# Expert phase: the first tail's row transposes and their copy out of PSUM moved from the prologue into expert 0

A Trainium2 kernel in raw Bass, reviewed for correctness before it was run.

## The reference

~~~python
import math
import jax, jax.numpy as jnp
from jax import lax
import numpy as np
D_MODEL = 1024
BATCH = 1
SEQ = 2048
DEPTH = 1
DEC_BATCH = 8
DEC_SEQ = 1
PAST_LEN = 16384
PAGE_SIZE = 128
D_MIX = D_MODEL
W_A = D_MIX // 2
H_A = 4
DH_A = W_A // H_A
W_B = D_MIX - W_A
G_B = 4
DG_B = W_B // G_B
CHUNK_B = 128
MLSTM_CHUNK = 128
CONV_W = 4
QK_W = 2 * W_A
D_IN = QK_W + 2 * W_A + 2 * H_A + 2 * W_B
SPLIT_POINTS = (QK_W, QK_W + W_A, QK_W + 2 * W_A, QK_W + 2 * W_A + H_A, QK_W + 2 * W_A + 2 * H_A, QK_W + 2 * W_A + 2 * H_A + W_B)
N_GROUPS = 4
EXPERTS_PER_GROUP = 8
N_EXPERTS = N_GROUPS * EXPERTS_PER_GROUP
TOP_K_IN_GROUP = 2
D_FF_EXPERT = D_MODEL // 2
MOE_BLOCK = 128
PLE_DIM = 256
EPS = 1e-6
kernel_name = 'hymba_mlstm_chunkmlp_hmoe_step'
def rmsnorm(x, g):
    xf = x.astype(jnp.float32)
    y = xf * lax.rsqrt(jnp.mean(xf * xf, axis=-1, keepdims=True) + EPS)
    return (y * g.astype(jnp.float32)).astype(x.dtype)
def _mlstm_chunk_step(carry, chunk):
    C, n, m = carry
    q, k, v, ig, lf = chunk
    L = q.shape[2]
    b = jnp.cumsum(lf, axis=-1)
    causal = jnp.tril(jnp.ones((L, L), dtype=bool))
    d_log = jnp.where(causal, b[..., :, None] - b[..., None, :] + ig[..., None, :], -jnp.inf)
    inter = b + m[..., None]
    m_t = jnp.maximum(inter, jnp.max(d_log, axis=-1))
    s = jnp.einsum('bhtd,bhsd->bhts', q, k) * jnp.exp(d_log - m_t[..., None])
    w_inter = jnp.exp(inter - m_t)
    num = w_inter[..., None] * jnp.einsum('bhvd,bhtd->bhtv', C, q) + jnp.einsum('bhts,bhsv->bhtv', s, v)
    nq = w_inter * jnp.einsum('bhd,bhtd->bht', n, q) + jnp.sum(s, axis=-1)
    h = num / jnp.maximum(jnp.abs(nq), jnp.exp(-m_t))[..., None]
    m_new = m_t[..., -1]
    w_state = jnp.exp(b[..., -1:] - b + ig - m_new[..., None])
    decay = jnp.exp(b[..., -1] + m - m_new)
    C_new = decay[..., None, None] * C + jnp.einsum('bhs,bhsv,bhsd->bhvd', w_state, v, k)
    n_new = decay[..., None] * n + jnp.einsum('bhs,bhsd->bhd', w_state, k)
    return (C_new, n_new, m_new), h
def mlstm(q, k, v, ig, lf, C0, n0, m0):
    B, H, L, d = q.shape
    Lc = min(L, MLSTM_CHUNK)
    nC = L // Lc
    def to_chunks(a):
        return jnp.moveaxis(a.reshape((B, H, nC, Lc) + a.shape[3:]), 2, 0)
    (C, n, m), hs = lax.scan(_mlstm_chunk_step, (C0, n0, m0),
                             (to_chunks(q), to_chunks(k), to_chunks(v), to_chunks(ig), to_chunks(lf)))
    h = jnp.moveaxis(hs, 0, 2).reshape(B, H, L, d)
    return h, (C, n, m)
def chunk_mlp(u, v, w_s_l, b_s_l, vn_g):
    B, L, _ = v.shape
    Lc = min(L, CHUNK_B)
    nC = L // Lc
    vn = rmsnorm(jax.nn.gelu(v).reshape(B, L, G_B, DG_B), vn_g.reshape(G_B, DG_B))
    w = w_s_l[:, :Lc, :Lc] * jnp.tril(jnp.ones((Lc, Lc), dtype=w_s_l.dtype))
    z = jnp.einsum('gts,bnsgc->bntgc', w, vn.reshape(B, nC, Lc, G_B, DG_B)) + b_s_l[:, :Lc].T[:, :, None]
    out = jax.nn.gelu(u) * z.reshape(B, L, W_B)
    return out, vn.reshape(B, L, W_B)
def parallel_mixer(xn, conv_buf, C0, n0, m0, w_in_l, conv_w_l, conv_b_l, b_i, b_f, hn_g, vn_g, w_s_l, b_s_l, w_out_l):
    B, L, _ = xn.shape
    qk_pre, v_a, o_a, ig, fg, u_b, v_b = jnp.split(xn @ w_in_l, SPLIT_POINTS, axis=-1)
    xp = jnp.concatenate([conv_buf.astype(qk_pre.dtype), qk_pre], axis=1)
    qk = conv_b_l
    for j in range(CONV_W):
        qk = qk + xp[:, j:j + L] * conv_w_l[j]
    qk = jax.nn.silu(qk)
    new_conv = xp[:, L:]
    q, k = jnp.split(qk, 2, axis=-1)
    def heads(a):
        return a.reshape(B, L, H_A, DH_A).transpose(0, 2, 1, 3).astype(jnp.float32)
    ig_h = (ig + b_i).astype(jnp.float32).transpose(0, 2, 1)
    lf_h = jax.nn.log_sigmoid((fg + b_f).astype(jnp.float32)).transpose(0, 2, 1)
    h_a, (C, n, m) = mlstm(heads(q), heads(k) * (DH_A ** -0.5), heads(v_a), ig_h, lf_h,
                           C0.astype(jnp.float32), n0.astype(jnp.float32), m0.astype(jnp.float32))
    h_a = rmsnorm(h_a, hn_g.reshape(H_A, 1, DH_A)).transpose(0, 2, 1, 3).reshape(B, L, W_A)
    h_a = h_a.astype(xn.dtype) * jax.nn.sigmoid(o_a)
    h_b, v_rows = chunk_mlp(u_b, v_b, w_s_l, b_s_l, vn_g)
    y = jnp.concatenate([h_a, h_b], axis=-1) @ w_out_l
    return y, (new_conv, C.astype(C0.dtype), n.astype(n0.dtype), m.astype(m0.dtype), v_rows)
def grouped_ffn(xf, expert_idx, weights, w1_l, w3_l, w2_l):
    T, D = xf.shape
    A = T * TOP_K_IN_GROUP
    e_flat = expert_idx.reshape(A)
    tok = jnp.repeat(jnp.arange(T, dtype=jnp.int32), TOP_K_IN_GROUP)
    w_flat = weights.reshape(A)
    order = jnp.argsort(e_flat)
    e_sorted = e_flat[order]
    counts = jnp.zeros((N_EXPERTS,), jnp.int32).at[e_flat].add(1)
    padded = (counts + MOE_BLOCK - 1) // MOE_BLOCK * MOE_BLOCK
    start = jnp.cumsum(counts) - counts
    pstart = jnp.cumsum(padded) - padded
    dest = pstart[e_sorted] + (jnp.arange(A, dtype=jnp.int32) - start[e_sorted])
    n_blocks = -(-A // MOE_BLOCK) + N_EXPERTS
    n_rows = n_blocks * MOE_BLOCK
    row_tok = jnp.full((n_rows,), T, jnp.int32).at[dest].set(tok[order])
    row_w = jnp.zeros((n_rows,), w_flat.dtype).at[dest].set(w_flat[order])
    block_expert = jnp.minimum(jnp.searchsorted(jnp.cumsum(padded), jnp.arange(n_blocks, dtype=jnp.int32) * MOE_BLOCK, side='right'), N_EXPERTS - 1)
    x_pad = jnp.concatenate([xf, jnp.zeros((1, D), xf.dtype)], axis=0)
    x_blocks = x_pad[row_tok].reshape(n_blocks, MOE_BLOCK, D)
    def expert_block(args):
        xb, e = args
        return (jax.nn.silu(xb @ w1_l[e]) * (xb @ w3_l[e])) @ w2_l[e]
    y = lax.map(expert_block, (x_blocks, block_expert)).reshape(n_rows, D)
    return jax.ops.segment_sum(y * row_w[:, None], row_tok, num_segments=T + 1)[:T]
def hier_moe(x, rg_w, rg_b, re_w, re_b, w1_l, w3_l, w2_l):
    B, L, D = x.shape
    T = B * L
    xf = x.reshape(T, D)
    g_prob = jax.nn.softmax((xf @ rg_w + rg_b).astype(jnp.float32), axis=-1)
    g_sel = jnp.argmax(g_prob, axis=-1)
    g_w = jnp.take_along_axis(g_prob, g_sel[:, None], axis=-1)
    e_logits = (xf @ re_w + re_b).astype(jnp.float32).reshape(T, N_GROUPS, EXPERTS_PER_GROUP)
    e_logits = jnp.take_along_axis(e_logits, g_sel[:, None, None], axis=1)[:, 0]
    top_v, top_i = lax.top_k(e_logits, TOP_K_IN_GROUP)
    weights = g_w * jax.nn.softmax(top_v, axis=-1)
    expert_idx = (g_sel[:, None] * EXPERTS_PER_GROUP + top_i).astype(jnp.int32)
    y = grouped_ffn(xf, expert_idx, weights.astype(x.dtype), w1_l, w3_l, w2_l)
    return y.reshape(B, L, D)
def trunk_layer(x, p, conv_buf, C0, n0, m0, lp):
    (g_mix, w_in_l, conv_w_l, conv_b_l, b_i, b_f, hn_g, vn_g, w_s_l, b_s_l, w_out_l,
     g_ffn, rg_w, rg_b, re_w, re_b, w1_l, w3_l, w2_l, w_ple_l, ple_g, w_pg) = lp
    mix, new_state = parallel_mixer(rmsnorm(x, g_mix), conv_buf, C0, n0, m0, w_in_l, conv_w_l, conv_b_l,
                                    b_i, b_f, hn_g, vn_g, w_s_l, b_s_l, w_out_l)
    h = x + mix
    h = h + hier_moe(rmsnorm(h, g_ffn), rg_w, rg_b, re_w, re_b, w1_l, w3_l, w2_l)
    h = h + jax.nn.sigmoid(h @ w_pg) * rmsnorm(p @ w_ple_l, ple_g)
    return h, new_state
def setup_inputs(seed: int = 0) -> dict:
    key = jax.random.key(seed)
    ks = iter(jax.random.split(key, 48))
    def nrm(shape, scale):
        return scale * jax.random.normal(next(ks), shape, jnp.float32)
    def gain(shape):
        return 1.0 + nrm(shape, 0.05)
    f_bias = jnp.linspace(3.0, 6.0, H_A, dtype=jnp.float32)[None, :] + nrm((DEPTH, H_A), 0.1)
    return {
        'x_prompt': nrm((BATCH, SEQ, D_MODEL), 1.0),
        'x_sample': nrm((DEC_BATCH, DEC_SEQ, D_MODEL), 1.0),
        'state_C': nrm((DEPTH, DEC_BATCH, H_A, DH_A, DH_A), 0.3),
        'state_n': nrm((DEPTH, DEC_BATCH, H_A, DH_A), 0.3),
        'state_m': jax.random.uniform(next(ks), (DEPTH, DEC_BATCH, H_A), jnp.float32, -1.0, 2.0),
        'state_conv': nrm((DEPTH, DEC_BATCH, CONV_W - 1, QK_W), 1.0),
        'p_prompt': nrm((DEPTH, BATCH, SEQ, PLE_DIM), 1.0),
        'p_sample': nrm((DEPTH, DEC_BATCH, DEC_SEQ, PLE_DIM), 1.0),
        'norm_mix_g': gain((DEPTH, D_MODEL)),
        'w_in': nrm((DEPTH, D_MODEL, D_IN), D_MODEL ** -0.5),
        'conv_w': nrm((DEPTH, CONV_W, QK_W), CONV_W ** -0.5),
        'conv_b': nrm((DEPTH, QK_W), 0.02),
        'b_igate': nrm((DEPTH, H_A), 0.1),
        'b_fgate': f_bias,
        'hnorm_g': gain((DEPTH, W_A)),
        'vnorm_g': gain((DEPTH, W_B)),
        'w_s': nrm((DEPTH, G_B, CHUNK_B, CHUNK_B), CHUNK_B ** -0.5),
        'b_s': 1.0 + nrm((DEPTH, G_B, CHUNK_B), 0.1),
        'w_out': nrm((DEPTH, D_MIX, D_MODEL), D_MIX ** -0.5),
        'norm_ffn_g': gain((DEPTH, D_MODEL)),
        'router_g_w': nrm((DEPTH, D_MODEL, N_GROUPS), D_MODEL ** -0.5),
        'router_g_b': nrm((DEPTH, N_GROUPS), 0.01),
        'router_e_w': nrm((DEPTH, D_MODEL, N_EXPERTS), D_MODEL ** -0.5),
        'router_e_b': nrm((DEPTH, N_EXPERTS), 0.01),
        'w1': nrm((DEPTH, N_EXPERTS, D_MODEL, D_FF_EXPERT), D_MODEL ** -0.5),
        'w3': nrm((DEPTH, N_EXPERTS, D_MODEL, D_FF_EXPERT), D_MODEL ** -0.5),
        'w2': nrm((DEPTH, N_EXPERTS, D_FF_EXPERT, D_MODEL), D_FF_EXPERT ** -0.5),
        'w_ple': nrm((DEPTH, PLE_DIM, D_MODEL), PLE_DIM ** -0.5),
        'ple_norm_g': gain((DEPTH, D_MODEL)),
        'w_ple_gate': nrm((DEPTH, D_MODEL, D_MODEL), D_MODEL ** -0.5),
        'final_norm_g': gain((D_MODEL,)),
    }
def reference(x_prompt, x_sample, state_C, state_n, state_m, state_conv, p_prompt, p_sample,
              norm_mix_g, w_in, conv_w, conv_b, b_igate, b_fgate, hnorm_g, vnorm_g, w_s, b_s, w_out,
              norm_ffn_g, router_g_w, router_g_b, router_e_w, router_e_b, w1, w3, w2,
              w_ple, ple_norm_g, w_ple_gate, final_norm_g):
    B = x_prompt.shape[0]
    f32 = jnp.float32
    hp = x_prompt
    hs = x_sample
    Cp, np_, mp, cbp = [], [], [], []
    Cs, ns, ms, cbs, vs = [], [], [], [], []
    for l in range(DEPTH):
        lp = (norm_mix_g[l], w_in[l], conv_w[l], conv_b[l], b_igate[l], b_fgate[l], hnorm_g[l], vnorm_g[l],
              w_s[l], b_s[l], w_out[l], norm_ffn_g[l], router_g_w[l], router_g_b[l], router_e_w[l], router_e_b[l],
              w1[l], w3[l], w2[l], w_ple[l], ple_norm_g[l], w_ple_gate[l])
        hp, (cb_p, C_p, n_p, m_p, _) = trunk_layer(
            hp, p_prompt[l], jnp.zeros((B, CONV_W - 1, QK_W), x_prompt.dtype),
            jnp.zeros((B, H_A, DH_A, DH_A), f32), jnp.zeros((B, H_A, DH_A), f32), jnp.zeros((B, H_A), f32), lp)
        hs, (cb_s, C_s, n_s, m_s, v_s) = trunk_layer(
            hs, p_sample[l], state_conv[l], state_C[l], state_n[l], state_m[l], lp)
        Cp.append(C_p); np_.append(n_p); mp.append(m_p); cbp.append(cb_p)
        Cs.append(C_s); ns.append(n_s); ms.append(m_s); cbs.append(cb_s); vs.append(v_s)
    y_prompt = rmsnorm(hp, final_norm_g)
    y_sample = rmsnorm(hs, final_norm_g)
    return (y_prompt, y_sample,
            jnp.stack(Cp), jnp.stack(np_), jnp.stack(mp), jnp.stack(cbp),
            jnp.stack(Cs), jnp.stack(ns), jnp.stack(ms), jnp.stack(cbs), jnp.stack(vs))
_drawn_inputs = setup_inputs
def setup_inputs(seed=0):
    import zlib
    import numpy as np
    out = dict(_drawn_inputs(seed))
    spreads = {}
    factors = {'router_g_b': 8.0, 'router_e_b': 4.867}
    for name, (base, spread) in spreads.items():
        noise = np.random.default_rng([zlib.crc32(name.encode()), seed]).standard_normal(out[name].shape)
        drawn = base * np.exp(spread * noise) if base else spread * noise
        out[name] = __import__('jax').numpy.asarray(drawn.astype(out[name].dtype))
    for name, factor in factors.items():
        out[name] = (out[name] * factor).astype(out[name].dtype)
    return out
~~~

## The kernel before

This version passed the check below.

Parts that the change does not touch are left out, as marked.

~~~python
from contextlib import ExitStack
import concourse.bass as bass
from concourse import mybir
F32 = mybir.dt.float32
F32R = mybir.dt.float32r
I32 = mybir.dt.int32
ALU = mybir.AluOpType
ACT = mybir.ActivationFunctionType
AX = mybir.AxisListType.X
P = 128
D = 1024
KD = D // P
SEQ = 2048
NT = SEQ // P
NS = 8
NTILE = NT + 1
H = 4
QK = 1024
DIN = 3080
C_V, C_O, C_G, C_U, C_B = 1024, 1536, 2048, 2056, 2568
CW = 4
NG, EPG = 4, 8
NE = NG * EPG
FF = 512
KF = FF // P
CAP = SEQ + P
TAIL = 32
TILES = P // TAIL
MAXT = NE + (SEQ + NS) * 2 // TAIL
SPARE = (MAXT + 1 - NE) * TAIL // NT
PLE = 256
KP = PLE // P
PARTS = 3
SLOTS = 4
PART = KD * FF
PIECE = 2 * 512
PIECES = PART // PIECE
RING = 5
DVE_CONSTS = 8
WG = H * (KD - 1) + P
EPS = 1e-6
BIG = 1e30
RH = PART // 2
GELU_A = 0.044715
GELU_C = 0.7978845608028654
KSCALE = float(P) ** -0.5
TB = NS * H
VQ = P // TB
VI = P // VQ
# ... lines 50 to 61 left out
def program(nc, a, o):
    with ExitStack() as whole:
        def sem(name):
            return whole.enter_context(nc.semaphore(name))
        def dram(name, shape, dt=F32):
            return nc.dram_tensor(name, shape, dt, kind="Internal").ap()
        def keep(name, shape, dt=F32):
            return whole.enter_context(nc.sbuf_tensor(name, shape, dt))
# ... lines 70 to 80 left out
        PS = [whole.enter_context(nc.psum_tensor(f"bank{i}", [P, 512], F32)) for i in range(8)]
# ... lines 82 to 108 left out
        with ExitStack() as body:
            w_hi.append(body.enter_context(nc.sbuf_tensor("w_hi2", [P, PART], F32R)))
            w_lo.append(body.enter_context(nc.sbuf_tensor("w_lo2", [P, PART], F32R)))
            with ExitStack() as mix_scope:
                def sb(name, shape, dt=F32):
                    return mix_scope.enter_context(nc.sbuf_tensor(name, shape, dt))
# ... lines 115 to 128 left out
                RW, RB, FS, BS = D + 512, D + 512 + KD * (NG + NE), D + 512 + (KD + 1) * (NG + NE), D + 512 + (KD + 1) * (NG + NE) + 2 * H
# ... lines 130 to 135 left out
                def own_sem(name):
                    owned.append(nc.alloc_semaphore(name=name))
# ... lines 138 to 156 left out
                W_COLS = (0, 512, C_V, C_O, C_U, C_B)
                T = [PS[0], PS[1]]
# ... lines 159 to 212 left out
                with ExitStack() as one_scope:
                    def s1(name, shape, dt=F32):
                        return one_scope.enter_context(nc.sbuf_tensor(name, shape, dt))
# ... lines 216 to 250 left out
                    A, B, SS, MS, N = PS[2], PS[3], PS[4], PS[5], [PS[6], PS[7]]
                    GATES = MS[:, 0:2 * P]
                    GATE_I, GATE_F = ([MS[at_:at_ + H, w * P:(w + 1) * P] for w in range(2)] for at_ in (0, 32))
                    GATE_I, GATE_F = ((*at_, MS[lo:lo + H, 0:P]) for at_, lo in ((GATE_I, 64), (GATE_F, 96)))
                    COLS = MS[:, 256:256 + 2 * H]
# ... lines 256 to 293 left out
                    with nc.Block() as block:
# ... lines 295 to 407 left out
                        def _(pe):
# ... lines 409 to 535 left out
                            chunks(step)(pe)
                            def tail_transposes():
                                pe.wait_ge(state_done, NT)
                                for h in range(H):
# ... lines 540 to 544 left out
                                ins.then_inc(pw_steps, 1)
                            project(pe, T[1], 1, 5 * PIECES, tail_transposes).then_inc(vb_mm, 1)
                        @block.scalar
                        def _(act):
# ... lines 549 to 677 left out
                        def _(dve):
                            TT, TS, STT = dve.tensor_tensor, dve.tensor_scalar, dve.scalar_tensor_tensor
# ... lines 680 to 943 left out
                with ExitStack() as two_scope:
                    def s2(name, shape, dt=F32):
                        return two_scope.enter_context(nc.sbuf_tensor(name, shape, dt))
# ... lines 947 to 968 left out
                    VC = VI // 8
                    CHUNKS = VI // VC
                    CPIECE = VC * P
                    dec = shared[:, 0:32 + 6 * VI + 5 * P + 3 * CPIECE]
                    G = lambda c, w=1: dec[:, c:c + w]
# ... lines 974 to 996 left out
                    A, B, SS, Q = PS[2], PS[3], PS[4], [PS[5], PS[6]]
                    LOG = PS[7][:, 0:NG + NE]
                    POS = SS[:, 0:NE]
# ... lines 1000 to 1038 left out
                    with nc.Block() as block:
# ... lines 1040 to 1337 left out
                        def _(dve):
                            TT, TS, STT = dve.tensor_tensor, dve.tensor_scalar, dve.scalar_tensor_tensor
# ... lines 1340 to 1385 left out
                            def route_1(u, r):
# ... lines 1387 to 1390 left out
                                R = lambda ap: ap[0:r]
# ... lines 1392 to 1453 left out
                            def sample_c(c):
                                rows_ = slice(c * VC, (c + 1) * VC)
                                C = d_c[c % 2]
# ... lines 1457 to 1555 left out
                        def _(pool):
# ... lines 1557 to 1586 left out
                            TT = lambda out, a0, a1, op: pool.tensor_tensor(out, a0, a1, op)
                            TS = lambda out, a0, s0, s1_, op0, op1=None: (pool.tensor_scalar(out, a0, s0, s1_, op0, op1) if op1 else
# ... lines 1589 to 1686 left out
            with ExitStack() as expert_scope:
                def eb(name, shape, dt=F32):
                    return expert_scope.enter_context(nc.sbuf_tensor(name, shape, dt))
# ... lines 1690 to 1709 left out
                UP_T, DOWN_T = H1[:, 0:2 * P], H3[:, 0:D // TILES]
                HID_T, X_T = Y[1][:, 0:P], AT[0][:, 2 * P:4 * P]
                K_OF = ((0, 1), (1, KF))
                parts_of = lambda bank, n: quarter(bank)[:, 0:K_OF[n][1] - K_OF[n][0], :]
                (xe_tp, xe_hi_ready, xe_lo_ready, h1_mm, h3_mm, tanh_done, up_done, hid_ready, hid_tp, hidT_hi_ready, hidT_lo_ready,
                 tails_done, y1_mm, y_in, y_stored, place_steps) = [sem(n) for n in (
                     "xe_tp xe_hi_ready xe_lo_ready h1_mm h3_mm tanh_done up_done hid_ready hid_tp hidT_hi_ready hidT_lo_ready "
                     "tails_done y1_mm y_in y_stored place_steps").split()]
                (t_entry, t_rows, t_xtp, t_x_in, t_up_mm, t_tanh, t_up, t_hid, t_hid_tp, t_hidT_in, t_down_mm, t_y_in, t_stored) = [sem(n) for n in (
                    "t_entry t_rows t_xtp t_x_in t_up_mm t_tanh t_up t_hid t_hid_tp t_hidT_in t_down_mm t_y_in t_stored").split()]
                def behind(e):
                    return 0 if isinstance(e, int) and e == NE - 1 else e + 1
# ... lines 1722 to 1770 left out
                with nc.Block() as block:
# ... lines 1772 to 1796 left out
                        sp_.wait_ge(spare_filled, 16 * NT)
                        sp_.wait_ge(rows_loaded, 16)
                        load(0, 0, 1)
                        sp_.wait_ge(lo_ready, 1)
                        sp_.wait_ge(w1_lo, 1)
                        load(0, 0, 2)
                        load(1, 1, 0)
                        load(1, 1, 1)
                        each_expert(sp_, expert)
                        sp_.wait_ge(tails_done, NE)
                        sp_.dma_start(w_ple, a["w_ple"][0].rearrange("(k p) n -> p k n", p=P)).then_inc(late_loaded, 16)
                        sp_.dma_start(pleg_b, a["ple_norm_g"][0, :].partition_broadcast(P)).then_inc(late_loaded, 16)
                        for b in range(2):
                            sp_.dma_start(p_in[b], p_rows[b * P:(b + 1) * P, :]).then_inc(pp_sem[b], 16)
                    @block.gpsimd
                    def _(pool):
                        def load_list(e):
                            hold(pool, rows_loaded, 16 * e)
                            pool.dma_start(entry[:, :], list_dram[bass.ds(e * CAP, P), :]).then_inc(entry_loaded, 16)
                        def gather(e):
                            hold(pool, entry_loaded, 16 * e + 16)
                            hold(pool, xe_tp, e)
                            pool.indirect_dma_start(out=rows_in[:, :], out_offset=None, in_=hn_dram[0:NT * P + NS, :],
                                                    in_offset=bass.IndirectOffsetOnAxis(ap=entry[:, 0:1], axis=0)
                                                    ).then_inc(rows_loaded, 16)
                        def gather_tail(i, at):
                            at = nc.s_assert_within(at, P, NE * CAP - TAIL, skip_runtime_bounds_check_because="a tail begins behind its expert's first rows")
                            hold(pool, t_rows, 16 * i)
                            pool.dma_start(entry_t[:, :], list_dram[bass.ds(at, TAIL), :]).then_inc(t_entry, 16)
                            hold(pool, t_entry, 16 * i + 16)
                            hold(pool, t_xtp, i)
                            pool.indirect_dma_start(out=rows_t[:, :], out_offset=None, in_=hn_dram[0:NT * P + NS, :],
                                                    in_offset=bass.IndirectOffsetOnAxis(ap=entry_t[:, 0:1], axis=0)
                                                    ).then_inc(t_rows, 16)
                        def split_w1(e, two, j):
                            cols = slice(RH, 2 * RH)
                            hold(pool, hi_ready, 6 * e + 2)
                            pool.tensor_tensor(w_lo[0][:, cols], raw_of(e, j, 0)[:, cols], w_hi[0][:, cols].bitcast(F32),
                                               ALU.subtract).then_inc(w1_lo, 1)
                        def expert(e, two, j):
                            q = behind(e)
                            if not last(e):
                                gather(e + 1)
                            first, end = span(pool, q)
                            with pool.Fori(first, end) as i:
                                left = nc.s_assert_within(end - i - 1, 0, CAP // TAIL, skip_runtime_bounds_check_because="i runs from first to end - 1")
                                more = nc.s_assert_within((left + 127) >> 7, 0, 1, skip_runtime_bounds_check_because="left is at most 68")
                                at = q * CAP + (i + 1 - first) * TAIL + P
                                if last(e):
                                    gather_tail(i + 1, at - TAIL + more * TAIL)
                                elif isinstance(e, int) and e == NE - 2:
                                    past = nc.s_assert_within(q * CAP + (end - first) * TAIL, q * CAP, NE * CAP,
                                                              skip_runtime_bounds_check_because="an expert has up to CAP rows")
                                    gather_tail(i + 1, at - (past >> (17 * more)))
                                else:
                                    rest = nc.s_assert_within(CAP - (end - first) * TAIL, 0, CAP - TAIL,
                                                              skip_runtime_bounds_check_because="an expert has up to CAP rows")
                                    gather_tail(i + 1, at + (rest >> (12 * more)))
                            if not last(e):
                                if not isinstance(e, int) or e + 2 < NE:
                                    load_list(e + 2)
                                split_w1(e + 1, *follow(two, j))
                        load_list(1)
                        pool.dma_start(entry_t[:, :], list_dram[CAP + P:CAP + P + TAIL, :]).then_inc(t_entry, 16)
                        hold(pool, t_entry, 16)
                        pool.indirect_dma_start(out=rows_t[:, :], out_offset=None, in_=hn_dram[0:NT * P + NS, :],
                                                in_offset=bass.IndirectOffsetOnAxis(ap=entry_t[:, 0:1], axis=0)).then_inc(t_rows, 16)
                        each_expert(pool, expert)
                    @block.tensor
                    def _(pe):
                        def transposes(e, n):
                            pe.wait_ge(rows_loaded, 16 * e + 16)
                            for k in range(4 * n, 4 * n + 4):
                                ins = pe.transpose(T[n][:, (k % 4) * P:(k % 4 + 1) * P], rows_in[:, k * P:(k + 1) * P], ident[:, :])
                            if n:
                                ins.then_inc(xe_tp, 1)
                        def tail_transposes():
                            for k in range(KD):
                                ins = pe.transpose(X_T[:, k * TAIL:(k + 1) * TAIL], rows_t[:, k * P:(k + 1) * P], ident[0:TAIL, 0:TAIL])
                            ins.then_inc(t_xtp, 1)
                        def first_down(k):
                            wh, wl = w_down(w_hi), w_down(w_lo)
                            pe.matmul(Y[0][:, :], hidT_hi[:, k, :], wh[:, k, 0:512], start=(k == 0), stop=False)
                            pe.matmul(Y[0][:, :], hidT_hi[:, k, :], wl[:, k, 0:512], start=False, stop=False)
                            pe.matmul(Y[0][:, :], hidT_lo[:, k, :], wh[:, k, 0:512], start=False, stop=(k == KF - 1))
                        def tail(i, e, two, j):
                            for m in range(2):
                                for c in range(2):
                                    pe.wait_ge(*tail_in(e, two, j, m, c))
                            pe.wait_ge(t_x_in, i + 1)
                            w13 = raw13[1 - j][:, :].rearrange("p (m k n) -> p m k n", m=2, k=KD)
                            for k in range(KD):
                                for q in range(TILES):
                                    ins = pe.matmul(UP_T[q * TAIL:(q + 1) * TAIL, :].rearrange("p (m n) -> p m n", m=2), xT_t[:, k, :],
                                                    w13[:, :, k, q * P:(q + 1) * P], start=(k == 0), stop=(k == KD - 1))
                            ins.then_inc(t_up_mm, 1)
                            if not isinstance(e, int) or e > 0:
                                pe.wait_ge(y_in, 2 * e)
                            for c in range(2):
                                wait_lo(pe, e, 2, c)
                            pe.wait_ge(hidT_lo_ready, 2 * e + 2)
                            first_down(0)
                            pe.wait_ge(t_rows, 16 * i + 32)
                            first_down(1)
                            tail_transposes()
                            pe.wait_ge(t_hid, i + 1)
                            pe.transpose(HID_T, hid_t[:, :], ident[:, :]).then_inc(t_hid_tp, 1)
                            first_down(2)
                            first_down(3)
                            for c in range(2):
                                pe.wait_ge(*tail_in(e, two, j, 2, c))
                            pe.wait_ge(t_y_in, i + 1)
                            pe.wait_ge(t_hidT_in, i + 1)
                            w2 = raw2[:, :].rearrange("p (k n) -> p k n", k=KF)
                            width = D // TILES
                            for k in range(KF):
                                for q in range(TILES):
                                    ins = pe.matmul(DOWN_T[q * TAIL:(q + 1) * TAIL, :], hidT_t[:, k * TAIL:(k + 1) * TAIL],
                                                    w2[:, k, q * width:(q + 1) * width], start=(k == 0), stop=(k == KF - 1))
                            ins.then_inc(t_down_mm, 1)
                        def expert(e, two, j):
                            pe.wait_ge(xe_lo_ready, 2 * e + 2)
                            for m, (bank, done) in enumerate(((H1, h1_mm), (H3, h3_mm))):
                                for c in range(2):
                                    wait_lo(pe, e, m, c)
                                wh, wl = w_up(w_hi, m), w_up(w_lo, m)
                                for k in range(KD):
                                    pe.matmul(bank[:, :], x_hi[:, k, :], wh[:, k, :], start=(k == 0), stop=False)
                                    pe.matmul(bank[:, :], x_hi[:, k, :], wl[:, k, :], start=False, stop=False)
                                    ins = pe.matmul(bank[:, :], x_lo[:, k, :], wh[:, k, :], start=False, stop=(k == KD - 1))
                                ins.then_inc(done, 1)
                            for n in range(2):
                                if not last(e):
                                    transposes(e + 1, n)
                                if n == 0:
                                    first, end = span(pe, behind(e))
                                pe.wait_ge(hid_ready, 2 * e + n + 1)
                                for k in range(*K_OF[n]):
                                    ins = pe.transpose(quarter(AT[n])[:, k - K_OF[n][0], :], hid[:, k * P:(k + 1) * P], ident[:, :])
                                ins.then_inc(hid_tp, 1)
                            with pe.Fori(first, end) as i:
                                tail(i, e, two, j)
                            wh, wl = w_down(w_hi), w_down(w_lo)
                            for k in range(KF):
                                ins = pe.matmul(Y[1][:, :], hidT_hi[:, k, :], wh[:, k, 512:1024], start=(k == 0), stop=False)
                                if k == 0:
                                    ins.then_inc(tails_done, 1)
                                pe.matmul(Y[1][:, :], hidT_hi[:, k, :], wl[:, k, 512:1024], start=False, stop=False)
                                ins = pe.matmul(Y[1][:, :], hidT_lo[:, k, :], wh[:, k, 512:1024], start=False, stop=(k == KF - 1))
                            ins.then_inc(y1_mm, 1)
                        for n in range(2):
                            transposes(0, n)
                        pe.wait_ge(t_rows, 16)
                        tail_transposes()
                        each_expert(pe, expert)
                    @block.scalar
                    def _(act):
                        def copy(out, in_):
                            return act.activation(out, in_, ACT.Copy)
                        def x_halves(e):
                            act.wait_ge(xe_tp, e + 1)
                            for n in range(2):
                                copy(x_hi[:, 4 * n:4 * n + 4, :], quarter(T[n])).then_inc(xe_hi_ready, 1)
                        def tail_x(i):
                            act.wait_ge(t_xtp, i + 1)
                            copy(xT_t[:, :, :], X_T.rearrange("p (k n) -> p k n", k=KD)).then_inc(t_x_in, 1)
                        def split(e, two, j, m):
                            for c in range(2):
                                act.wait_ge(*raw_in(e, two, j, m, c))
                                cols = slice(c * RH, (c + 1) * RH)
                                copy(w_hi[m][:, cols], raw_of(e, j, m)[:, cols]).then_inc(hi_ready, 1)
                        def tail(i, e):
                            act.wait_ge(t_up_mm, i + 1)
                            act.activation(tanh_t[:, :], UP_T[:, 0:P], ACT.Tanh, scale=0.5).then_inc(t_tanh, 1)
                            tail_x(i + 1)
                            act.wait_ge(t_hid_tp, i + 1)
                            copy(hidT_t[:, :], HID_T).then_inc(t_hidT_in, 1)
                            act.wait_ge(t_down_mm, i + 1)
                            act.wait_ge(t_stored, 16 * i + 16)
                            copy(y_t[:, :], DOWN_T).then_inc(t_y_in, 1)
                            act.wait_ge(t_y_in, i + 2)
                            row = nc.s_assert_within(i * TAIL + e * P + P, P, NE * P + (MAXT - 1) * TAIL,
                                                     skip_runtime_bounds_check_because="i is below MAXT and e below NE")
                            act.dma_start(y_dram[bass.ds(row, TAIL), :].rearrange("t (q n) -> q t n", q=TILES), y_t[:, :]).then_inc(t_stored, 16)
                        def y_halves(e):
                            if not isinstance(e, int) or e > 0:
                                act.wait_ge(y_stored, 16 * e)
                            for n, done in enumerate((tails_done, y1_mm)):
                                act.wait_ge(done, e + 1)
                                copy(y_sb[:, n * 512:(n + 1) * 512], Y[n][:, :]).then_inc(y_in, 1)
                        def y_out(e):
                            mine = act.value_load(blk[0:1, 0, bass.ds(e, 1)], min_val=0, max_val=MAXT - 1)
                            before = NE - 1 if isinstance(e, int) and e == 0 else e - 1
                            row = nc.s_assert_within(mine * TAIL + before * P, 0, (NE - 1) * P + (MAXT - 1) * TAIL,
                                                     skip_runtime_bounds_check_because="first is below MAXT and e below NE")
                            act.wait_ge(y_in, 2 * e + 2)
                            act.dma_start(y_dram[bass.ds(row, P), :], y_sb[:, :]).then_inc(y_stored, 16)
                        def expert(e, two, j):
                            split(e, two, j, 1)
                            if not isinstance(e, int) or e > 0:
                                y_halves(e - 1)
                            split(e, two, j, 2)
                            if not isinstance(e, int) or e > 0:
                                y_out(e - 1)
                            first, end = span(act, behind(e))
                            act.wait_ge(h1_mm, e + 1)
                            act.activation(tanh_h[:, :], H1[:, :], ACT.Tanh, scale=0.5).then_inc(tanh_done, 1)
                            split(e + 1, *follow(two, j), 0)
                            for n in range(2):
                                act.wait_ge(hid_tp, 2 * e + n + 1)
                                copy(hidT_hi[:, slice(*K_OF[n]), :], parts_of(AT[n], n)).then_inc(hidT_hi_ready, 1)
                            if not last(e):
                                x_halves(e + 1)
                            with act.Fori(first, end) as i:
                                tail(i, e)
                        act.sem_inc(t_stored, 16)
                        act.sem_inc(t_y_in, 1)
                        x_halves(0)
                        tail_x(0)
                        each_expert(act, expert)
                        split(NE, NE // 2, 0, 1)
                        y_halves(NE - 1)
                        y_out(NE - 1)
                        total = count_all(act)
                        act.wait_ge(t_stored, total * 16 + 16)
                        act.wait_ge(y_stored, NE * 16)
                        act.sem_inc(turn, 1)
                    @block.vector
                    def _(dve):
                        STT = dve.scalar_tensor_tensor
                        def x_halves(e):
                            for n in range(2):
                                dve.wait_ge(xe_hi_ready, 2 * e + n + 1)
                                dve.tensor_tensor(x_lo[:, 4 * n:4 * n + 4, :], quarter(T[n]), x_hi[:, 4 * n:4 * n + 4, :].bitcast(F32),
                                                  ALU.subtract).then_inc(xe_lo_ready, 1)
                        def split(e, two, j, m, halves=(0, 1)):
                            for c in halves:
                                cols = slice(c * RH, (c + 1) * RH)
                                dve.wait_ge(hi_ready, 6 * e + 2 * m + c + 1)
                                dve.tensor_tensor(w_lo[m][:, cols], raw_of(e, j, m)[:, cols], w_hi[m][:, cols].bitcast(F32),
                                                  ALU.subtract).then_inc(w1_lo if isinstance(e, int) and (e, m, c) == (0, 0, 1) else lo_ready, 1)
                        def tail(i):
                            dve.wait_ge(t_tanh, i + 1)
                            STT(up_t[:, :], tanh_t[:, :], 1.0, UP_T[:, 0:P], ALU.add, ALU.mult).then_inc(t_up, 1)
                            dve.wait_ge(t_up, i + 1)
                            STT(hid_t[:, :], up_t[:, :], 0.5, UP_T[:, P:2 * P], ALU.mult, ALU.mult).then_inc(t_hid, 1)
                        def choices_rows():
                            TT = dve.tensor_tensor
                            dve.tensor_scalar(rowbase[:, :, :], lead[:, :, :], float(-CAP), float(NE * CAP), ALU.mult, ALU.add).then_inc(place_steps, 1)
                            dve.wait_ge(place_steps, 1)
                            TT(hot[:, :, :, :], rowbase[:, :, :].unsqueeze(3).to_broadcast([P, 2, NTILE, NE]),
                               ecap[:, :].unsqueeze(1).unsqueeze(1).to_broadcast([P, 2, NTILE, NE]), ALU.is_equal).then_inc(place_steps, 1)
                            dve.wait_ge(place_steps, 2)
                            TT(hot[:, :, :, :], hot[:, :, :, :], seen[:, :].unsqueeze(1).unsqueeze(1).to_broadcast([P, 2, NTILE, NE]),
                               ALU.mult).then_inc(place_steps, 1)
                            dve.wait_ge(place_steps, 3)
                            dve.tensor_reduce(rowbase[:, :, :], hot[:, :, :, :], AX, ALU.add).then_inc(place_steps, 1)
                            dve.wait_ge(place_steps, 4)
                            STT(yrow[:, :, :], rowbase[:, :, :], float(-NE * (CAP - P) - P), place[:, :, :], ALU.add, ALU.add).then_inc(place_steps, 1)
                            dve.wait_ge(place_steps, 5)
                        def expert(e, two, j):
                            x_halves(e)
                            first, end = span(dve, behind(e))
                            split(e, two, j, 1)
                            if last(e):
                                dve.wait_ge(xe_tp, NE)
                                choices_rows()
                            split(e, two, j, 2)
                            dve.wait_ge(tanh_done, e + 1)
                            STT(up[:, :], tanh_h[:, :], 1.0, H1[:, :], ALU.add, ALU.mult).then_inc(up_done, 1)
                            dve.wait_ge(up_done, e + 1)
                            dve.wait_ge(h3_mm, e + 1)
                            for n in range(2):
                                cols = slice(K_OF[n][0] * P, K_OF[n][1] * P)
                                STT(hid[:, cols], up[:, cols], 0.5, H3[:, cols], ALU.mult, ALU.mult).then_inc(hid_ready, 1)
                            for n in range(2):
                                dve.wait_ge(hidT_hi_ready, 2 * e + n + 1)
                                ks = slice(*K_OF[n])
                                dve.tensor_tensor(hidT_lo[:, ks, :], parts_of(AT[n], n), hidT_hi[:, ks, :].bitcast(F32),
                                                  ALU.subtract).then_inc(hidT_lo_ready, 1)
                            split(e + 1, *follow(two, j), 0, (0, 1) if last(e) else (0,))
                            with dve.Fori(first, end) as i:
                                tail(i)
                        split(0, 0, 0, 0)
                        each_expert(dve, expert)
                        split(NE, NE // 2, 0, 1)
        with ExitStack() as late:
            def sb(name, shape, dt=F32):
                return late.enter_context(nc.sbuf_tensor(name, shape, dt))
            h_in = [sb(f"h_in{b}", [P, D]) for b in range(2)]
            y1 = [sb(f"y1_{b}", [P, D]) for b in range(2)]
            y2 = [sb(f"y2_{b}", [P, D]) for b in range(2)]
            pre = sb("pre", [P, D])
            yi = [sb(f"yi{b}", [P, 2], I32) for b in range(2)]
            gain_loaded = sem("gain_loaded")
            pg_hi, pg_lo = [[bank[n][:, :].rearrange("p (k n) -> p k n", k=KD) for n in range(2)] for bank in (w_hi, w_lo)]
            sb("space_3", [P, 112])
            hT_hi = [sb(f"hT_hi{b}", [P, KD, P], F32R) for b in range(2)]
            hT_lo = [sb(f"hT_lo{b}", [P, KD, P], F32R) for b in range(2)]
            hs = sb("hs", [P, 4 * D])
            h2 = [hs[:, b * D:(b + 1) * D] for b in range(2)]
            h3 = hs[:, 2 * D:3 * D]
            outb = hs[:, 3 * D:4 * D]
            hx = sb("hx", [P, 4 * D])
            tg = hx[:, 0:D]
            emb = hx[:, 2 * D:3 * D]
            junk3 = hx[:, 3 * D:4 * D]
            hz = sb("hz", [P, 544])
            pT = [hz[:, b * PLE:(b + 1) * PLE].rearrange("p (k n) -> p k n", k=KP) for b in range(2)]
            st3 = hz[:, 512:544]
            T, PT, L, G = PS[0:2], PS[2], PS[3:5], PS[5:7]
            (ptp, pre_ready, yi_ready, h2_part, h2_ready, tp3, hT_hi_ready, hT_lo_ready, pT_ready, ple_mm, gate_mm, ple_sq, gate_tanh,
             ple_rstd, em1, em2, h3_ready, h3_sq, h3_rstd, out_ready, out_stored, pl_steps, p3_steps) = [sem(n) for n in (
                "ptp pre_ready yi_ready h2_part h2_ready tp3 hT_hi_ready hT_lo_ready pT_ready ple_mm gate_mm ple_sq gate_tanh "
                "ple_rstd em1 em2 h3_ready h3_sq h3_rstd out_ready out_stored pl_steps p3_steps").split()]
            hp_sem = [sem(f"hp_loaded{b}") for b in range(2)]
            yg_sem = [sem(f"y_gathered{b}") for b in range(2)]
            def half(ap, n, r=P):
                return ap[0:r, n * 512:(n + 1) * 512]
            def tiles(tile):
                def loop(eng):
                    for b in range(2):
                        tile(b, 0, b, P, P, P)
                    with eng.Fori(1, NT // 2 - 1) as pair:
                        for b in range(2):
                            tile(pair * 2 + b, pair, b, P, P, P)
                    tile(NT - 2, NT // 2 - 1, 0, P, P, NS)
                    tile(NT - 1, NT // 2 - 1, 1, P, NS, 0)
                    tile(NT, NT // 2, 0, NS, 0, 0)
                return loop
            def early(t):
                return isinstance(t, int) and t == 1
            with nc.Block() as block:
                y_out = o["y_p"].rearrange("b s d -> (b s) d")
                @block.sync
                def _(sp_):
                    def load_h(t, b, r):
                        sp_.dma_start(h_in[b][0:r, :], h_dram[bass.ds(t * P, r), :]).then_inc(hp_sem[b], 16)
                    def load(t, b, r):
                        load_h(t, b, r)
                        src = p_rows[bass.ds(t * P, P), :] if r == P else a["p_sample"][0].rearrange("b s d -> (b s) d")
                        sp_.dma_start(p_in[b][0:r, :], src).then_inc(pp_sem[b], 16)
                    def tile(t, turn, b, r, r1, r2):
                        if r2:
                            sp_.wait_ge(h2_ready, t + 1)
                            sp_.wait_ge(ptp, t + 1)
                            load(t + 2, b, r2)
                        sp_.wait_ge(out_ready, t + 1)
                        dst = y_out[bass.ds(t * P, P), :] if r == P else o["y_s"].rearrange("b s d -> (b s) d")
                        sp_.dma_start(dst, outb[0:r, :]).then_inc(out_stored, 16)
# ... lines 2147 to 2265 left out
                def _(dve):
                    STT = dve.scalar_tensor_tensor
# ... lines 2268 to 2306 left out
_INS = ["x_prompt", "x_sample", "state_C", "state_n", "state_m", "state_conv", "p_prompt", "p_sample", "norm_mix_g",
# ... lines 2308 to 2310 left out
_OUTS = [("y_p", (1, SEQ, D)), ("y_s", (NS, 1, D)), ("C_p", (1, 1, H, P, P)), ("n_p", (1, 1, H, P)), ("m_p", (1, 1, H)),
         ("conv_p", (1, 1, CW - 1, QK)), ("C_s", (1, NS, H, P, P)), ("n_s", (1, NS, H, P)), ("m_s", (1, NS, H)),
         ("conv_s", (1, NS, CW - 1, QK)), ("v_s", (1, NS, 1, 512))]
def kernel(**inputs):
# ... lines 2315 to 2319 left out
    for name in _INS:
        v = np.ascontiguousarray(inputs[name])
        arrays[f"in_{name}"] = v
        a[name] = nc.dram_tensor(f"in_{name}", v.shape, mybir.dt.from_np(v.dtype), kind="ExternalInput").ap()
    for name, shape in _OUTS:
        o[name] = nc.dram_tensor(f"out_{name}", shape, F32, kind="ExternalOutput").ap()
# ... lines 2326 to 2329 left out
~~~

## The change

The tensor engine should start expert 0's up projections without first waiting for the gather of the first 32-row tail. The wait on `t_rows` and the eight tail transposes therefore move behind expert 0's `H1`/`H3` matmuls, where the tensor engine would otherwise wait for the activation. The scalar engine's matching copy `tail_x(0)` moves behind its `hidT_hi` copies of expert 0, just before the tail loop that first needs `xT_t`. All later tails keep their pipeline inside the loops.

~~~diff
--- before.py
+++ after.py
@@ -1924,8 +1924,11 @@
                                     pe.matmul(bank[:, :], x_hi[:, k, :], wh[:, k, :], start=(k == 0), stop=False)
                                     pe.matmul(bank[:, :], x_hi[:, k, :], wl[:, k, :], start=False, stop=False)
                                     ins = pe.matmul(bank[:, :], x_lo[:, k, :], wh[:, k, :], start=False, stop=(k == KD - 1))
                                 ins.then_inc(done, 1)
+                            if isinstance(e, int) and e == 0:
+                                pe.wait_ge(t_rows, 16)
+                                tail_transposes()
                             for n in range(2):
                                 if not last(e):
                                     transposes(e + 1, n)
                                 if n == 0:
@@ -1945,10 +1948,8 @@
                                 ins = pe.matmul(Y[1][:, :], hidT_lo[:, k, :], wh[:, k, 512:1024], start=False, stop=(k == KF - 1))
                             ins.then_inc(y1_mm, 1)
                         for n in range(2):
                             transposes(0, n)
-                        pe.wait_ge(t_rows, 16)
-                        tail_transposes()
                         each_expert(pe, expert)
                     @block.scalar
                     def _(act):
                         def copy(out, in_):
@@ -2004,16 +2005,17 @@
                             split(e + 1, *follow(two, j), 0)
                             for n in range(2):
                                 act.wait_ge(hid_tp, 2 * e + n + 1)
                                 copy(hidT_hi[:, slice(*K_OF[n]), :], parts_of(AT[n], n)).then_inc(hidT_hi_ready, 1)
+                            if isinstance(e, int) and e == 0:
+                                tail_x(0)
                             if not last(e):
                                 x_halves(e + 1)
                             with act.Fori(first, end) as i:
                                 tail(i, e)
                         act.sem_inc(t_stored, 16)
                         act.sem_inc(t_y_in, 1)
                         x_halves(0)
-                        tail_x(0)
                         each_expert(act, expert)
                         split(NE, NE // 2, 0, 1)
                         y_halves(NE - 1)
                         y_out(NE - 1)
~~~

## The check

The check is the build for the chip, then a run in the instruction-level simulator with its race detector on. The run must end, and the outputs must be finite and agree with the reference within bounds. The ways it can end:

A. it passes
B. a data race: two accesses to the same memory (SBUF, PSUM or DRAM) that nothing orders, a PSUM bank conflict among them
C. a semaphore race: a wait that different increments can meet, or an increment or clear that is not ordered with a wait and can change what the wait sees
D. deadlock or hang: instructions wait on each other for ever, whether the build finds the cycle, the simulator stops, or the run times out
E. NaN or inf turns up in an output or on the way
F. wrong values: finite, but they differ from the reference by more than the check allows
G. a read of memory that was never written or still holds another tile's data, or an access out of bounds
H. the build refuses the kernel: no space, an operand or instruction that the hardware rules do not allow, or a check of the builder such as low-precision accumulation
I. the chip stops the program with an error

## The review, before the run

**Counts.** `tail_transposes()` still runs once before any loop trip, so `t_xtp` is 1 before tail 0. `tail_x(0)` still gives `t_x_in` 1, which `tail(0)` awaits with `pe.wait_ge(t_x_in, i + 1)`. The guard `isinstance(e, int) and e == 0` matches the peeled first expert that `y_halves` and `y_out` already assume. These counts are safe.

**Deadlock.** The tensor engine now waits for `t_rows >= 16` after the up matmuls. The Pool queue issues that gather before `each_expert`, and it depends only on `rows_loaded` and `t_entry`.
- In expert 0, Pool may now stop at `hold(pool, t_xtp, i)` with value 1 until the up matmuls are done.
- Those matmuls need splits by ScalarE and VectorE only. Pool's first split is for expert 1. No cycle arises.
- ScalarE reaches `tail_x(0)` after `hid_tp >= 2`. The tensor engine posts `t_xtp` before either `hid_tp`, so that wait is already met.

**SBUF.** `rows_t` is read after `t_rows`, and its next gather is held on `t_xtp`. `xT_t` is read after `t_x_in`, and its next write waits for `t_up_mm`. Both are ordered.

**PSUM, PE against readers.** `X_T` is `AT[0][:, 2 * P:4 * P]`. The hidden transposes of group 0 go to `AT[0][:, 0:P]`, the same bank.
- In expert 0 both PE writes finish before `hid_tp` reaches 1.
- The next PE write to `AT[0]` is either the tail loop's `tail_transposes` or expert 1's hidden transposes. The first comes after `t_x_in` and `hidT_lo_ready >= 2`. The second comes after `xe_lo_ready >= 4`, which follows `x_halves(1)` on both engines.
- The hidden transpose clears the bank's written-bits after `X_T` was filled. The data stays, as with the four transposes packed in each `T[n]`. This is safe.

**PSUM, ScalarE against VectorE: least trusted.** After the first `hidT_hi` copy, `hidT_hi_ready` becomes 1. VectorE then runs `dve.tensor_tensor(hidT_lo[:, ks, :], parts_of(AT[n], n), ...)`, reading `AT[0]` columns 0–127 on all partitions. ScalarE goes on to copy `AT[1]`, then runs `tail_x(0)`, reading `AT[0]` columns 256–511 on all partitions.

No line makes ScalarE wait for that VectorE subtraction. The last thing it awaits is `hid_tp >= 2`. That leads back through PE to `hid_ready >= 2`, which VectorE posts before the subtraction. `hidT_lo_ready` is awaited by PE only, and later.

The old order closed this pair: `tail_x(0)` preceded `tanh_done`, which VectorE awaits before making `hid`. Later tails close it too. `tail_x(i + 1)` needs a `t_xtp` that PE posts after `pe.wait_ge(hidT_lo_ready, 2 * e + 2)`.

The columns are disjoint and both accesses are reads, so no bytes are corrupted by ordinary reasoning. The Trainium skill's PSUM page, however, says two engines on one bank and quadrant collide, ScalarE read with VectorE read included.

By time the overlap is unlikely. Seven PE transposes lie between the two `hid_tp` posts, and a 384-column copy follows. The subtraction covers 128 columns, roughly 260 ns. A detector that judges by ordering at bank level would still report it. One that looks only for a write among the two, or only at overlap in time, would not.

**Numerics and build.** The same instructions run with the same operands and dtypes. No allocation changes.

Chances: A 0.42, B 0.50, C 0.01, D 0.03, E 0.01, F 0.01, G 0.01, H 0.005, I 0.005.

Forecast: B

## The result

The version failed with a data race.

~~~text
PsumBankConflict: PSUM bank conflict (core 0): Activation READ(bank4) and the earlier DVE READ(bank4) both use PSUM bank 4, partitions 0-31, and nothing orders them: the earlier instruction is DVE instruction #2214 and engine Activation is only synchronized with DVE instructions through #2213. Two engines may not access one 2048-byte PSUM bank within the same 32-partition quadrant at the same time, reads included and whether or not their bytes overlap (here partitions 0-127 on DVE and 0-127 on Activation): the bank is one single-ported RAM per partition and the hardware does not arbitrate. On trn2 the NEFF runs to completion and NRT reports TRAINIUM_NC_ERROR_TYPE_PSUM_COLLISION (NRT_EXEC_COMPLETED_WITH_ERR, code 1004), a colliding read can return corrupted data and a colliding Activation or DVE write is mostly dropped; measured for every pairing of a PE write, an Activation read or write and a DVE read or write in one block, clean across quadrants and across banks. Order the two with a semaphore wait, or put them on different banks. (neuron-cc's scheduler fences such pairs, in a pass concourse does not run; Tile serializes the accesses to each PSUM bank.)
Prior Instruction I-8724 : DVE TensorTensor wait:S[hidT_hi_ready]>=1 out=[dt.float32r@hidT_lo_set:[[512, 128], [1, 128]]] in=[dt.float32@bank4_set:[[512, 128], [1, 128]], dt.float32@hidT_hi_set:[[512, 128], [1, 128]]] op=AluOpType.subtract  update:S[hidT_lo_ready]++1
Current Instruction I-8023 : ACT Activation wait:S[t_xtp]>=1 out=[dt.float32@xT_t_set:[[256, 128], [1, 256]]] in=[dt.float32@bank4_set+256:[[512, 128], [1, 256]], 0, 1, 0] func=ActivationFunctionType.Copy  update:S[t_x_in]++1
~~~

## The repair

A later version passed the same check. Against the failing version:

~~~diff
--- before.py
+++ after.py
@@ -1927,18 +1927,20 @@
                                 ins.then_inc(done, 1)
                             if isinstance(e, int) and e == 0:
                                 pe.wait_ge(t_rows, 16)
                                 tail_transposes()
                             for n in range(2):
                                 if not last(e):
                                     transposes(e + 1, n)
                                 if n == 0:
                                     first, end = span(pe, behind(e))
+                                    if isinstance(e, int) and e == 0:
+                                        pe.wait_ge(t_x_in, 1)
                                 pe.wait_ge(hid_ready, 2 * e + n + 1)
                                 for k in range(*K_OF[n]):
                                     ins = pe.transpose(quarter(AT[n])[:, k - K_OF[n][0], :], hid[:, k * P:(k + 1) * P], ident[:, :])
                                 ins.then_inc(hid_tp, 1)
                             with pe.Fori(first, end) as i:
                                 tail(i, e, two, j)
                             wh, wl = w_down(w_hi), w_down(w_lo)
                             for k in range(KF):
                                 ins = pe.matmul(Y[1][:, :], hidT_hi[:, k, :], wh[:, k, 512:1024], start=(k == 0), stop=False)
@@ -1997,23 +1999,23 @@
                             if not isinstance(e, int) or e > 0:
                                 y_halves(e - 1)
                             split(e, two, j, 2)
                             if not isinstance(e, int) or e > 0:
                                 y_out(e - 1)
                             first, end = span(act, behind(e))
                             act.wait_ge(h1_mm, e + 1)
                             act.activation(tanh_h[:, :], H1[:, :], ACT.Tanh, scale=0.5).then_inc(tanh_done, 1)
                             split(e + 1, *follow(two, j), 0)
+                            if isinstance(e, int) and e == 0:
+                                tail_x(0)
                             for n in range(2):
                                 act.wait_ge(hid_tp, 2 * e + n + 1)
                                 copy(hidT_hi[:, slice(*K_OF[n]), :], parts_of(AT[n], n)).then_inc(hidT_hi_ready, 1)
-                            if isinstance(e, int) and e == 0:
-                                tail_x(0)
                             if not last(e):
                                 x_halves(e + 1)
                             with act.Fori(first, end) as i:
                                 tail(i, e)
                         act.sem_inc(t_stored, 16)
                         act.sem_inc(t_y_in, 1)
                         x_halves(0)
                         each_expert(act, expert)
                         split(NE, NE // 2, 0, 1)
~~~

## Which parts matter

Each of these was run through the same check:

- only the part of the repair at lines 1936 to 1936 (from `pe.wait_ge(hid_ready, 2 * e + n + 1)`) of the failing version: deadlocked ("DeadlockException: Deadlock detected! / simulate(): machine quiescent with 13 timeline(s) still parked — deadlock: /   core 0 I-6067: parked on SemWait { wait: SyncWait { sync_type: semaphore, id: 190, ant_name: Some("lo_ready"), wait_mode: sem_ge_imm, wait_value: Some(10), wait_reg: None }, receive_overhead_ns: 0 }")
- only the part of the repair at lines 2006 to 2006 (from `for n in range(2):`) of the failing version: failed with a data race ("PsumBankConflict: PSUM bank conflict (core 0): PE WRITE(bank4) and the earlier Activation READ(bank4) both use PSUM bank 4, partitions 0-31, and nothing orders them: the earlier instruction is Activation instruction #626 and engine PE is only synchronized with Activation instructions through #623. Two engines may not access one 2048-byte PSUM bank within the same 32-partition quadrant at the same time, reads included and whether or not their bytes overlap (here partitions 0-127 on Activation and 0-127 on PE): the bank is one single-ported RAM per partiti")
- only the part of the repair at lines 2009 to 2010 (from `if isinstance(e, int) and e == 0:`) of the failing version: deadlocked ("DeadlockException: Deadlock detected! / simulate(): machine quiescent with 43 timeline(s) still parked — deadlock: /   core 0 I-6067: parked on SemWait { wait: SyncWait { sync_type: semaphore, id: 190, ant_name: Some("lo_ready"), wait_mode: sem_ge_imm, wait_value: Some(10), wait_reg: None }, receive_overhead_ns: 0 }")
- the repair without its part at lines 1936 to 1936 (from `pe.wait_ge(hid_ready, 2 * e + n + 1)`) of the failing version: failed with a data race ("PsumBankConflict: PSUM bank conflict (core 0): PE WRITE(bank4) and the earlier Activation READ(bank4) both use PSUM bank 4, partitions 0-31, and nothing orders them: the earlier instruction is Activation instruction #626 and engine PE is only synchronized with Activation instructions through #623. Two engines may not access one 2048-byte PSUM bank within the same 32-partition quadrant at the same time, reads included and whether or not their bytes overlap (here partitions 0-127 on Activation and 0-127 on PE): the bank is one single-ported RAM per partiti")
- the repair without its part at lines 2006 to 2006 (from `for n in range(2):`) of the failing version: deadlocked ("DeadlockException: Deadlock detected! / simulate(): machine quiescent with 12 timeline(s) still parked — deadlock: /   core 0 I-6067: parked on SemWait { wait: SyncWait { sync_type: semaphore, id: 190, ant_name: Some("lo_ready"), wait_mode: sem_ge_imm, wait_value: Some(10), wait_reg: None }, receive_overhead_ns: 0 }")
- the repair without its part at lines 2009 to 2010 (from `if isinstance(e, int) and e == 0:`) of the failing version: failed with a data race, as before

## Why

**The fault.** `X_T` is `AT[0][:, 2 * P:4 * P]`, and hidden group 0 is transposed into the first columns of the same `AT[0]`. The tool calls that bank 4. The change moved ScalarE's read of `X_T`, `tail_x(0)`, behind the `hidT_hi` copies of expert 0.

In expert 0 the events run as follows:
- ScalarE copies group 0 out of `AT[0]`, and `hidT_hi_ready` becomes 1.
- VectorE meets `dve.wait_ge(hidT_hi_ready, 2 * e + n + 1)` and subtracts with `parts_of(AT[n], n)`, reading bank 4 columns 0–127.
- ScalarE waits for `hid_tp >= 2`, copies group 1, then reads bank 4 columns 256–511 in `tail_x(0)`.

ScalarE's wait for `hid_tp >= 2` leads through the tensor engine to `hid_ready >= 2`, posted by VectorE's second `hid` instruction. The next VectorE instruction is the subtraction. That fits "only synchronized with DVE instructions through #2213" with the subtraction as #2214. The printed waits, `hidT_hi_ready>=1` and `t_xtp>=1`, are those of `e = 0`, `n = 0` and `i = 0`.

The old place was safe. `tail_x(0)` came before the activation that posts `tanh_done`, and VectorE awaits that before making `hid`.

**The repair.** It has three parts, and the runs show that each is needed.
- Line 2006 puts `tail_x(0)` before the `hidT_hi` copies. `hidT_hi_ready` is then posted after it in ScalarE's order, so the subtraction comes later.
- Line 1936 adds `pe.wait_ge(t_x_in, 1)`. In its new place `tail_x(0)` waits only for `t_xtp`, so the hidden transposes into bank 4 could start beside it. The run without this part reports PE WRITE against Activation READ. The tensor engine knows ScalarE only through #623. By the code order tanh, two copies of `split(e + 1, *follow(two, j), 0)`, `tail_x(0)`, the read is #626 when tanh is #623.
- Lines 2009–2010 remove the old call. With it kept, the race stays "as before".

The full chain is `t_x_in`, hidden transposes, `hid_tp`, `hidT_hi` copy, `hidT_hi_ready`, subtraction. It is a cure by real ordering, and no line of the repair is unrelated.

**The deadlocks.**
- Line 1936 alone: the tensor engine's `t_x_in` wait stands before its `hid_tp` posts. ScalarE's `hid_tp` wait stands before `tail_x(0)`, which posts `t_x_in`. Each waits for the other.
- Without line 2006: the same tensor engine wait stands, and no `tail_x(0)` is left to post `t_x_in`.
- Lines 2009–2010 alone: nothing posts the first `t_x_in`. `pe.wait_ge(t_x_in, i + 1)` stands before the post of `t_up_mm`, and ScalarE's wait for `t_up_mm` stands before `tail_x(i + 1)`. Each waits for the other.

The printed `lo_ready` wait for 10 is downstream in the first two. By the printed splits VectorE has posted 5 when it stops at `hidT_hi_ready`.

**Not settled.** Which engine owns the `lo_ready` wait is not shown, nor is the full message of the run "as before". Keeping the late place and adding `act.wait_ge(hidT_lo_ready, 1)` before `tail_x(0)` should also order the two reads (not run).

## On a chip

If the two reads overlapped, the chip would raise PSUM_COLLISION and could return wrong data to either reader; the Trainium skill's PSUM page measured this for ScalarE reads with VectorE reads, disjoint columns included. Nothing in the code orders them, but a 384-column copy stands on ScalarE between the `hidT_hi_ready` post that lets the subtraction start and `tail_x(0)`, and when VectorE's second `hid` instruction is late three transposes stand there too, so overlap looks unlikely by estimate. No chip run is shown.

## The review in hindsight

The forecast was right, and it named the pair the tool reported: the VectorE subtraction on `AT[0]` and `tail_x(0)`. The step that decided it was following ScalarE's last wait back to its source: "That leads back through PE to `hid_ready` >= 2, which VectorE posts before the subtraction." The tool's #2213 and #2214 fit exactly that. The review also found why the old order was safe, through `tanh_done`.

It left 0.42 on a pass because a detector "that looks only for a write among the two, or only at overlap in time, would not" report it. The skill page it cites already counts reads against reads and disjoint columns as collisions, and the check was described as a race detector, so the missing order deserved more weight.

The timing remark is slightly generous. "Seven PE transposes lie between the two `hid_tp` posts" is correct. If VectorE's second `hid` instruction finishes late, however, of the seven only the three that follow `hid_ready >= 2` are sure to stand between it and `tail_x(0)`. If ScalarE comes late from its split copies, `hid_tp` may already be 2, and then no transpose but just the 384-column copy stands between the `hidT_hi_ready` post and `tail_x(0)`. This did not affect the forecast.

## What to carry to other kernels

When an instruction that reads PSUM is moved, list every other engine that touches the same bank, reads and other columns included, and name the semaphore that orders each pair in the new place. An order that came free from the old position can be lost with the move. A move that cures one pair can open another: here the earlier read needed a new wait on the tensor engine before its next write to the bank. Before adding such a wait, check that its poster can run first: here the wait without the move deadlocked.
